# A change to a kernel

A Trainium2 kernel in Tile. Each change is traced through the code before it is run; then its result is given, and at the end why.

## The inputs

From the reference program:

~~~python
D_MODEL = 1024
BATCH = 1
SEQ = 512
DEPTH = 1
CTX_LEN = 256
GRID_W = 64
W_R = 1280
H_R = 5
BW = W_R // H_R
LRU_C = 8.0
CONV_R = 4
CONV_R_LEFT = 2
W_G = 1024
H_G = 8
GC = W_G // H_G
CHUNK = 128
D_FF = 2816
N_MOD = 6
EPS = 1e-6
OFF_RX = 0
OFF_RG = OFF_RX + W_R
OFF_U = OFF_RG + W_R
OFF_V = OFF_U + W_G
OFF_GR = OFF_V + W_G
OFF_GG = OFF_GR + D_MODEL
N_IN = OFF_GG + D_MODEL
_first_inputs = first_inputs
_narrow_inputs = first_inputs
CHUNK_2 = 64
SSM_WIDTH = 512
SSM_GROUP = 16
SSM_GROUPS = SSM_WIDTH // SSM_GROUP
SSM_STATE = 64
DT_MIN = 1e-3
DT_MAX = 1e-1
ATT_HEADS = 8
HEAD_DIM = 128
ATT_WIDTH = ATT_HEADS * HEAD_DIM
Q_BLOCK = 128
N_BRANCHES = 2
IN_SPLITS = (
    SSM_WIDTH,
    SSM_WIDTH + ATT_WIDTH,
    SSM_WIDTH + 2 * ATT_WIDTH,
    SSM_WIDTH + 3 * ATT_WIDTH,
    SSM_WIDTH + 3 * ATT_WIDTH + ATT_HEADS,
    SSM_WIDTH + 3 * ATT_WIDTH + ATT_HEADS + D_MODEL,
)
IN_COLS = SSM_WIDTH + 3 * ATT_WIDTH + ATT_HEADS + N_BRANCHES * D_MODEL
def setup_inputs(seed=0):
    out = dict(first_inputs(seed))
    for name, value in second_inputs(seed + 1).items():
        if name != "x":
            out[name + "_2"] = value
    return out
def setup_inputs(seed=0):
    import zlib
    import numpy as np
    out = dict(_drawn_inputs(seed))
    spreads = {}
    factors = {'mix_norm_g_2': 8.0,
     'ssm_a_re_2': 64.0,
     'ssm_a_im_2': 64.0,
     'ssm_log_step_2': 64.0,
     'ssm_b_re_2': 64.0,
     'ssm_b_im_2': 64.0,
     'ssm_c_re_2': 64.0,
     'ssm_c_im_2': 64.0,
     'fox_forget_bias_2': 4.307,
     'q_norm_g_2': 8.0,
     'k_norm_g_2': 8.0,
     'ffn_norm_g_2': 8.0,
     'peer_w_query_2': 3.311,
     'peer_sub_keys_2': 3.299,
     'peer_u_2': 3.655,
     'peer_v_2': 3.305}
    for name, (base, spread) in spreads.items():
        noise = np.random.default_rng([zlib.crc32(name.encode()), seed]).standard_normal(out[name].shape)
        drawn = base * np.exp(spread * noise) if base else spread * noise
        out[name] = __import__('jax').numpy.asarray(drawn.astype(out[name].dtype))
    for name, factor in factors.items():
        out[name] = (out[name] * factor).astype(out[name].dtype)
    return out
~~~

## The kernel

This version passes the check below. Parts that the changes do not touch are left out, as marked.

~~~python
import math
from contextlib import ExitStack
import numpy as np
import concourse.bass as bass
import concourse.tile as tile
from concourse import mybir
from concourse._compat import with_exitstack
F32 = mybir.dt.float32
F32R = mybir.dt.float32r
BF = mybir.dt.bfloat16
F16 = mybir.dt.float16
I32 = mybir.dt.int32
U32 = mybir.dt.uint32
AF = mybir.ActivationFunctionType
OP = mybir.AluOpType
AX = mybir.AxisListType
PSUM = bass.MemoryType.PSUM
T = 512
TC = 256
D = 1024
KT = D // 128
# ... lines 22 to 32 left out
_PAR = [("cc", 16), ("b_mod", 48), ("g_norm1", 8), ("conv_w", 40), ("conv_b", 10), ("lam", 20),
        ("ba", 20), ("bx", 20), ("g_norm2", 8), ("fcw", 198), ("fcb", 22), ("g_final", 8),
        ("mix_g", 8), ("ffn_g", 8), ("q_g", 1), ("k_g", 1), ("ssm_d", 4),
# ... lines 36 to 42 left out
class Later:
    def __init__(self, nc):
        self.calls = calls = []
        class Engine:
            def __init__(self, eng):
                self.eng = eng
            def __getattr__(self, name):
                return lambda *a, **k: calls.append((getattr(self.eng, name), a, k))
        self.vector, self.scalar, self.sync = Engine(nc.vector), Engine(nc.scalar), Engine(nc.sync)
# ... lines 52 to 56 left out
def tile_kernel(ctx: ExitStack, tc: tile.TileContext, I, out, dump=None, stop=None):
    nc = tc.nc
    dump = dump or (lambda name, ap: None)
    const = ctx.enter_context(tc.tile_pool(name="const", bufs=1))
    wp = ctx.enter_context(tc.tile_pool(name="wp", bufs=1))
    big = ctx.enter_context(tc.tile_pool(name="big", bufs=1))
    dr = ctx.enter_context(tc.tile_pool(name="dr", bufs=1, space=bass.MemoryType.DRAM))
    par = const.tile([128, NPAR], F32, name="par")
    nc.sync.dma_start(par, I["par"])
    def P(name, i=None, n=1):
        o, c = _POFF[name]
        return par[:, o:o + c] if i is None else par[:, o + i:o + i + n]
    jp = const.tile([128, 128], I32, name="jp")
    nc.gpsimd.iota(jp, pattern=[[1, 128]], base=0, channel_multiplier=-1)
    ident = const.tile([128, 128], F32, name="ident")
# ... lines 72 to 79 stand in the diff
    nc.vector.tensor_add(sel2, ident[:, 0:2], ident[:, 32:34])
    nc.vector.tensor_add(sel2, sel2, ident[:, 64:66])
    nc.vector.tensor_add(sel2, sel2, ident[:, 96:98])
    def load_raw(src, n, q=None):
        r = wp.tile([128, 1024], F32, name="raw", tag="raw", bufs=4)
        (q or nc.sync).dma_start(r[:, :n], src)
        return r
    def split_w(raw, n, eng=None):
        hi = wp.tile([128, 1024], F32R, name="whi", tag="whi", bufs=3)
        lo = wp.tile([128, 1024], F32R, name="wlo", tag="wlo", bufs=3)
        nc.scalar.activation(hi[:, :n], raw[:, :n], AF.Copy)
        (eng or nc.vector).tensor_tensor(out=lo[:, :n], in0=raw[:, :n], in1=hi[:, :n].bitcast(F32), op=OP.subtract)
        return hi, lo
    def load_w(src, n=1024, eng=None):
        return split_w(load_raw(src, n), n, eng)
    def mm3(ps, wh, wl, ah, al, first, last):
        nc.tensor.matmul(ps, wh, ah, start=first, stop=False)
        nc.tensor.matmul(ps, wh, al, start=False, stop=False)
        nc.tensor.matmul(ps, wl, ah, start=False, stop=last)
    ahead = {}
    def get_w(name, n, k0=0, k1=KT, eng=None):
        if (name, n, k0) not in ahead:
            ahead[name, n, k0] = load_w(I[name][n][:, k0:k1].rearrange("p k c -> p (k c)"), (k1 - k0) * 128, eng)
        return ahead[name, n, k0]
    def proj(ps, name, n, hi, lo, k0=0, k1=KT, kb=0, start=True, stop=True):
        kg = k1 - k0
        wh, wl = get_w(name, n, k0, k1)
        for k in range(kg):
            s = slice(k * 128, (k + 1) * 128)
            mm3(ps, wh[:, s], wl[:, s], hi[k0 + k - kb], lo[k0 + k - kb],
                start and k == 0, stop and k == kg - 1)
# ... lines 111 to 130 stand in the diff
        nc.vector.reciprocal(r, r)
        return r
    def bcast_tok(wk, psp, r, n):
        nt = n // 128
        dg = wk.tile([128, nt, 128], F32, name="dg", tag="dg", bufs=1)
        pr = psp.tile([128, 512], F32, name="pr", tag="mm")
        for t in range(nt):
            nc.vector.tensor_scalar(dg[:, t], ident, r[:, t:t + 1], None, op0=OP.mult)
            nc.tensor.matmul(pr[:, t * 128:(t + 1) * 128], ones, dg[:, t], start=True, stop=True)
        return pr[:, :n]
    def scaled_split(wk, pr, g, x, hi, lo, n, bias=None):
        t = wk.tile([128, n], F32, name="nt", tag="nt", bufs=2)
        nc.vector.scalar_tensor_tensor(t, pr, g, x, op0=OP.mult, op1=OP.mult)
        if bias is None:
            split_to(hi, lo, t)
        else:
            nc.scalar.activation(hi, t, AF.Identity, bias=bias)
            nc.vector.scalar_tensor_tensor(lo, t, bias, hi.bitcast(F32), op0=OP.add, op1=OP.subtract)
    modx = const.tile([128, 48], F32, name="modx")
    modc = const.tile([128, 16], F32, name="modc")
    cz = const.tile([128, 8, 32], F32, name="cz")
    nc.vector.memset(cz, 0.0)
    nc.scalar.activation(modc, P("cc"), AF.Tanh, scale=0.5)
# ... lines 154 to 161 stand in the diff
                k = 2 * h + j
                g = k % 4
                nc.tensor.matmul(pm[32 * g:32 * g + 32], cz[:, k], raw[:, j * 512:(j + 1) * 512],
                                 start=k < 4, stop=k >= 4)
# ... lines 166 to 173 stand in the diff
        nc.vector.tensor_tensor(out=modx[:, 4 * ch:4 * ch + 4], in0=pt[:, 0:8:2], in1=b, op=OP.add)
        if ch < 4:
            nc.vector.tensor_tensor(out=modc[:, 4 * ch:4 * ch + 4], in0=pt[:, 1:9:2], in1=b, op=OP.add)
    v = [None] * 4
    mid = ctx.enter_context(ExitStack())
    midp = mid.enter_context(tc.tile_pool(name="midp", bufs=1, side="right"))
    psA = mid.enter_context(ExitStack())
    psp = psA.enter_context(tc.tile_pool(name="ps1", bufs=4, space=PSUM))
    ps2 = psA.enter_context(tc.tile_pool(name="ps2", bufs=2, space=PSUM))
    lru = ctx.enter_context(ExitStack())
    ctp = lru.enter_context(tc.tile_pool(name="ctp", bufs=1))
    n1 = lru.enter_context(ExitStack())
    wk = n1.enter_context(tc.tile_pool(name="wk1", bufs=1))
    xt = wk.tile([128, KT, T], F32, name="xt")
    for k in range(0, KT, 4):
# ... lines 189 to 231 stand in the diff
    dump("hxl", hxl)
    if stop == "norm1":
        return
    def log1p_of(dst, e, pool, n, tag):
        z = pool.tile([128, n], F32, name=tag + "z")
        z2 = pool.tile([128, n], F32, name=tag + "w")
        nc.vector.tensor_scalar(z, e, 2.0, None, op0=OP.add)
        nc.vector.reciprocal(z, z)
# ... lines 240 to 246 left out
    sp2 = const.tile([128, 20], F32, name="sp2")
    sp4n = const.tile([128, 20], F32, name="sp4n")
    e1 = const.tile([128, 20], F32, name="e1")
    hba = const.tile([128, 20], F32, name="hba")
    hbx = const.tile([128, 20], F32, name="hbx")
    nc.scalar.activation(e1, P("lam"), AF.Abs)
    nc.scalar.activation(e1, e1, AF.Exp, scale=-1.0)
    log1p_of(sp2, e1, const, 20, "lp")
    nc.vector.tensor_scalar(e1, P("lam"), -1.0, 0.0, op0=OP.mult, op1=OP.max)
# ... lines 256 to 258 left out
    nc.vector.tensor_scalar(hba, P("ba"), 0.5, None, op0=OP.mult)
    nc.vector.tensor_scalar(hbx, P("bx"), 0.5, None, op0=OP.mult)
# ... lines 261 to 263 left out
    lp = lru.enter_context(tc.tile_pool(name="lp", bufs=2, reuse_waits="tile"))
    w0 = {}
    pre = {}
    def lru_w(h):
        w0[h] = load_w(I["w_lru"][h, 0])
    def lru_in(h):
        X = []
        for jt in range(2):
# ... lines 272 to 286 stand in the diff
            nc.gpsimd.memset(pad[:, 774:775], 0.0)
            nc.scalar.activation(pad[:, 2:258], pc[:, :TC], AF.Copy)
            nc.scalar.activation(pad[:, 262:774], px, AF.Copy)
            xr = lp.tile([128, W], F32, name="xr", tag="xr", bufs=4)
            nc.vector.tensor_scalar(xr, pad[:, 0:W], P("conv_w", n), P("conv_b", n), op0=OP.mult, op1=OP.add)
            for k in range(1, 4):
                nc.vector.scalar_tensor_tensor(xr, pad[:, k:k + W], P("conv_w", 10 * k + n), xr,
# ... lines 294 to 296 left out
            split_to(xh, xl, xr)
            X.append((xr, xh, xl))
        return X
    def lru_gates(h, X):
        S = []
        Q = lp.tile([128, 4, W], F32, name="Q", tag="Q", bufs=1)
        for d in range(2):
            wh, wl = load_w(I["w_lru"][h, d]) if d else w0[h]
            for jt in range(2):
                i = 10 * d + 2 * h + jt
                th = []
                for g in range(2):
                    pg = ps2.tile([128, 1024], F32, name="pg")
                    for k in range(2):
                        s = slice((g * 2 + k) * 256 + jt * 128, (g * 2 + k) * 256 + jt * 128 + 128)
                        _, xh, xl = X[k]
                        mm3(pg[:, 512:], wh[:, s], wl[:, s], xh[:, 260:], xl[:, 260:], k == 0, k == 1)
                        mm3(pg[:, 252:512], wh[:, s], wl[:, s], xh[:, :260], xl[:, :260], k == 0, k == 1)
                    t = lp.tile([128, W], F32, name="th1", tag="th1", bufs=3) if g else Q[:, 2 * d + jt]
                    nc.scalar.activation(t, pg[:, 252:], AF.Tanh, scale=0.5, bias=(hba, hbx)[g][:, i:i + 1])
                    th.append(t)
                a = lp.tile([128, W], F32, name="a", tag="a", bufs=4)
                nc.scalar.activation(a, th[0], AF.Exp, scale=sp4n[:, i:i + 1], bias=sp4n[:, i:i + 1])
                nc.scalar.activation(th[0], th[0], AF.Tanh, scale=sp2[:, i:i + 1], bias=sp2[:, i:i + 1])
# ... lines 321 to 323 left out
                S.append((d, 2 * h + jt, a, th[0], b))
        nc.scalar.activation(Q, Q, AF.Sqrt, scale=0.25)
        for d, n, a, q, b in S:
            nc.vector.tensor_tensor(out=b, in0=b, in1=q, op=OP.mult)
            hc, y = q[:, 512:768], q[:, 0:512]
            if d == 0:
                nc.vector.tensor_tensor_scan(out=hc, data0=a[:, :TC], data1=b[:, :TC], initial=0.0,
                                             op0=OP.mult, op1=OP.add)
                nc.vector.tensor_tensor_scan(out=ylru[:, n], data0=a[:, 260:], data1=b[:, 260:],
                                             initial=hc[:, TC - 1:TC], op0=OP.mult, op1=OP.add)
# ... lines 334 to 341 left out
    def v_cols(cv, mid=None):
        wv = [pre.pop(("v", cv))] if ("v", cv) in pre else [v_w(cv, 0)]
        wv.append(v_w(cv, 1))
        for t in range(4):
# ... lines 346 to 351 left out
            for k in range(KT):
                wh, wl = wv[k // 4]
# ... lines 354 to 384 left out
    ps = mid.enter_context(tc.tile_pool(name="psB", bufs=8, space=PSUM, reuse_waits="tile"))
    ck = ctx.enter_context(ExitStack())
    ckp = ck.enter_context(tc.tile_pool(name="ckp", bufs=1, reuse_waits="tile"))
    p2 = mid.enter_context(tc.tile_pool(name="p2", bufs=1, side="right", reuse_waits="tile"))
    def tmp(bufs=3, tag="tmp", dt=F32):
        return p2.tile([128, T], dt, name=tag, tag=tag, bufs=bufs)
    def psm():
        return ps.tile([128, T], F32, name="pmm", tag="mm")
# ... lines 393 to 407 left out
    def s5_consts(nc, wk):
# ... lines 409 to 415 left out
        def ts(o, a, s1, s2, op0, op1=None):
# ... lines 417 to 443 left out
        nc.scalar.activation(hs, th, AF.Sin, scale=0.5)
# ... lines 445 to 463 left out
        pr, pi = cs, sn
# ... lines 465 to 475 left out
        def powers(R, I_, n, pr, pi):
# ... lines 477 to 479 left out
            while w < n:
# ... lines 481 to 485 left out
                pr, pi = qr, qi
                w *= 2
            return pr, pi
        pr, pi = powers(EbR, EbI, 32, pr, pi)
# ... lines 490 to 508 left out
    s5t = s5_tables(s5mx.enter_context(tc.tile_pool(name="s5m", bufs=1, reuse_waits="tile")))
# ... lines 510 to 514 left out
    for n in range(10):
        pr = psm()
# ... lines 517 to 522 left out
    nc.scalar.activation(ss, ss, AF.Sqrt, scale=1.0 / D, bias=epsb)
# ... lines 524 to 527 left out
    for d in range(KT):
        pg = psm()
        proj(pg, "w_gr", d, *hx)
        th = tmp(tag="u", bufs=3)
        nc.scalar.activation(th, pg, AF.Tanh, scale=0.5)
# ... lines 533 to 537 left out
    ygh = p2.tile([128, 10, T], F32R, name="ygh", tag="yh")
    ygl = p2.tile([128, 10, T], F32R, name="ygl", tag="yl")
    for c in range(8):
        pu = psm()
        proj(pu, "w_u", c, *hx)
        u = tmp(tag="u", bufs=3)
        nc.scalar.activation(u, pu, GELU)
        pss = psm()
# ... lines 546 to 548 left out
        y = tmp()
# ... lines 550 to 553 left out
        split_to(ygh[:, c], ygl[:, c], y)
# ... lines 555 to 558 left out
    for d in range(KT):
        s5_go(N_GG)
        if d % 2 == 0:
            t = midp.tile([128, D], F32, name="thg", tag="v", bufs=4)
            thg += [t[:, :T], t[:, T:]]
        pg = psm()
        proj(pg, "w_gg", d, *hx)
        nc.scalar.activation(thg[d], pg, AF.Tanh, scale=0.5)
# ... lines 567 to 570 left out
    for d in range(KT):
        pp = psm()
        proj(pp, "w_pg", d, col(ygh, 8), col(ygl, 8))
        y = tmp()
        nc.vector.scalar_tensor_tensor(y, thg[d], 1.0, pp, op0=OP.add, op1=OP.mult)
        nc.vector.tensor_tensor(out=y, in0=y, in1=m[:, d], op=OP.add)
        split_to(mh[:, d], ml[:, d], y)
    ck.close()
    m2h = const.tile([128, 8], F32, name="m2h")
    nc.vector.tensor_scalar(m2h, modx[:, 16:24], 0.5, None, op0=OP.mult)
    xps = ctx.enter_context(ExitStack())
# ... lines 582 to 592 stand in the diff
    s5x = ctx.enter_context(ExitStack())
    s5p = s5x.enter_context(tc.tile_pool(name="s5p", bufs=1, side="right", reuse_waits="tile"))
    BT = [s5p.tile([128, 4, 128], F32, name=f"BT{i}") for i in range(2)]
    CD = [s5p.tile([128, 16, 32], F32, name=f"CD{i}") for i in range(3)]
    def s5_mats(nc, wk):
        def tt(o, a, b, op):
            nc.vector.tensor_tensor(out=o, in0=a, in1=b, op=op)
        b1 = wk.tile([128, 16, 16], F32, name="b1")
# ... lines 601 to 603 left out
        nc.scalar.dma_start(bre, I["b_re"])
        nc.scalar.dma_start(bim, I["b_im"])
# ... lines 606 to 609 left out
        for i, (xa, xb, op) in enumerate(((bre, bim, OP.subtract), (bim, bre, OP.add))):
# ... lines 611 to 613 left out
            for hf in range(2):
                sl = slice(64 * hf, 64 * hf + 64)
                tt(BD[i][sl, :, 16 * hf:16 * hf + 16], b1[sl], b2[sl], op)
        cc = [wk.tile([128, 16, 16], F32, name=f"cc{i}") for i in range(2)]
        for i, n in enumerate(("c_re", "c_im")):
            nc.scalar.dma_start(cc[i], I[n])
            nc.vector.memset(CD[i], 0.0)
            for hf in range(2):
                sl = slice(64 * hf, 64 * hf + 64)
# ... lines 623 to 625 left out
    def s5_bt(BD, psp):
        for i in range(2):
            pt = psp.tile([128, T], F32, name="pmm", tag="mm")
            for q in range(4):
                nc.tensor.transpose(pt[:, 128 * q:128 * q + 128],
                                    BD[i][:, 4 * q:4 * q + 4].rearrange("p s c -> p (s c)"), ident)
            nc.scalar.activation(BT[i].rearrange("p q c -> p (q c)"), pt, AF.Copy)
    ffn = ctx.enter_context(ExitStack())
    ps = ffn.enter_context(tc.tile_pool(name="psC", bufs=8, space=PSUM, reuse_waits="tile"))
    n2 = ffn.enter_context(ExitStack())
# ... lines 636 to 657 stand in the diff
    NP = 3
    pads = [fp.tile([128, 10, 66], F32, name=f"pad{i}") for i in range(NP)]
    for p in pads:
# ... lines 661 to 668 stand in the diff
        get_w("w_up", min(j + 1, 21))
        o = fp.tile([128, T], F32, name="cv", tag="cv", bufs=3)
        o3 = o.rearrange("p (r c) -> p r c", r=8)
        nc.vector.tensor_scalar(o3, pad[:, 0:8, 0:64], P("fcw", j), P("fcb", j), op0=OP.mult, op1=OP.add)
        for q in range(1, 9):
            nc.vector.scalar_tensor_tensor(o3, pad[:, q // 3:q // 3 + 8, q % 3:q % 3 + 64],
                                           P("fcw", 22 * q + j), o3, op0=OP.mult, op1=OP.add)
        nc.scalar.activation(o, o, GELU)
        return o
    def ffn_v(j, o):
        pv = psm()
        proj(pv, "w_up", 22 + j, *h2)
# ... lines 681 to 683 left out
        split_to(fh, fl, o)
        hid[j] = (fh, fl)
    def ffn_down(k0, kg, d):
        if True:
            pd = psm()
            proj(pd, "w_down", d, [hid[k][0] for k in range(k0, k0 + kg)],
                 [hid[k][1] for k in range(k0, k0 + kg)], k0, k0 + kg, kb=k0)
            nc.vector.scalar_tensor_tensor(x1[:, d], pd, modx[:, 40 + d:41 + d], x1[:, d], op0=OP.mult, op1=OP.add)
    s5x2 = ExitStack()
    s5w = s5x2.enter_context(tc.tile_pool(name="s5w", bufs=1, reuse_waits="tile"))
    later = Later(nc)
    BD = s5_mats(later, s5w)
    downs = []
    o = ffn_g(0)
    for j in range(22):
        o2 = ffn_g(j + 1) if j < 21 else None
        ffn_v(j, o)
        o = o2
        if j >= 1:
            later.run(S5N)
            if not later.calls and BD is not None:
                s5_bt(BD, ps)
                BD = None
        for _ in range(2 if len(downs) > 5 else 1):
            if downs:
                ffn_down(*downs.pop(0))
        if j in FGRP:
            k0 = max([x + 1 for x in FGRP if x < j], default=0)
            downs += [(k0, j + 1 - k0, d) for d in range(KT)]
    if BD is not None:
# ... lines 714 to 751 stand in the diff
    nx.close()
    xps.close()
    hb = (col(hbh, KT), col(hbl, KT))
    if stop == "h":
        return
    mp = b2.enter_context(tc.tile_pool(name="mp", bufs=1, side="right", reuse_waits="tile"))
    uT = mp.tile([128, 4, T], F32, name="uT")
# ... lines 759 to 766 stand in the diff
        pg = psm()
        proj(pg, "w2_gs", d, *hb)
        gsh[d] = mp.tile([128, T], F32, name="gsh", tag="gsh", bufs=3)
        nc.scalar.activation(gsh[d], pg, AF.Tanh, scale=0.5)
    ax = b2.enter_context(ExitStack())
    ac = ax.enter_context(tc.tile_pool(name="ac", bufs=1, reuse_waits="tile"))
    identb = ac.tile([128, 128], BF, name="identb")
# ... lines 774 to 779 left out
    for g in range(4):
        t = ac.tile([128, 128], F32, name=f"selq{g}")
        nc.vector.tensor_copy(t, ident[:, 32 * g:32 * g + 1].to_broadcast([128, 128]))
        selq.append(t)
# ... lines 784 to 792 left out
    nc.vector.tensor_scalar(qg, P("q_g"), 128.0 ** -0.5, None, op0=OP.mult)
    def forget_cum(fcp):
        fr = fcp.tile([128, KT, 8], F32, name="fr")
        nc.scalar.dma_start(fr, I["w2_f"])
# ... lines 797 to 802 left out
        pf = psm()
        for k in range(KT):
            mm3(pf, fh[:, k], fl[:, k], hbh[:, k], hbl[:, k], k == 0, k == KT - 1)
        lg = fcp.tile([128, T], F32, name="lg")
        nc.scalar.activation(lg, pf, AF.Identity, bias=P("f_b"))
        yield
        pt = psm()
        for t in range(4):
            nc.tensor.transpose(pt[:, t * 128:(t + 1) * 128], lg[:, t * 128:(t + 1) * 128], ident)
# ... lines 812 to 817 left out
        nc.scalar.activation(e, e, AF.Exp, scale=-1.0)
# ... lines 819 to 821 left out
        pc = psm()
# ... lines 823 to 835 left out
        pb = ps.tile([128, T], BF, name="pmb", tag="mm")
# ... lines 837 to 840 left out
    sx = b2.enter_context(ExitStack())
    S5 = {"n": 0, "sp": sx.enter_context(tc.tile_pool(name="sp", bufs=1, side="right", reuse_waits="tile"))}
    fcx = ExitStack()
    fc = forget_cum(fcx.enter_context(tc.tile_pool(name="fcp", bufs=1, side="right", reuse_waits="tile")))
# ... lines 845 to 877 left out
        py = S5["py"]
# ... lines 879 to 893 left out
    ap_ = ax.enter_context(tc.tile_pool(name="ap", bufs=1, reuse_waits="tile"))
    def f2(n, bufs, dt=F32):
        return ap_.tile([128, T], dt, name=n, tag=n, bufs=bufs)
    def a_proj(i, j):
# ... lines 898 to 901 left out
        s2 = f2("qs", 2)
# ... lines 903 to 909 left out
        nc.scalar.activation(rs, pa, AF.Sqrt, scale=1.0 / 128, bias=epsb)
        nc.vector.reciprocal(rs, rs)
        return rs
    def a_norm2(raw, rs):
        o = [None] * 4
        for j in (0, 2, 1, 3):
            pb = psm()
# ... lines 917 to 923 left out
    def a_v(i):
# ... lines 925 to 927 left out
        for t in range(4):
            pv = psm()
            ts = slice(t * 128, (t + 1) * 128)
            for k in range(KT):
                wh, wl = wv[k // 4]
# ... lines 933 to 960 left out
    def a_trans(p):
        o = []
        for j in range(4):
            pt = psm()
# ... lines 965 to 972 left out
    def a_gate(h):
        pg = psm()
        proj(pg, "w2_ga", h, *hb)
        tha = mp.tile([128, T], F32, name="tha", tag="gsh", bufs=3)
        nc.scalar.activation(tha, pg, AF.Tanh, scale=0.5)
# ... lines 978 to 989 left out
    pa = psm()
# ... lines 991 to 1010 left out
    for i in range(4):
        p = a_scores(2 * i, QK[0], QK[2])
        if i < 3:
            pa = psm()
# ... lines 1015 to 1032 left out
        if i < 3:
            g0 = a_gate(2 * i + 2)
            a_sums(pa, raw, (2, 3))
            rs = a_norm1(pa)
# ... lines 1037 to 1049 left out
    sx.close()
    gx = b2.enter_context(ExitStack())
    gp = gx.enter_context(tc.tile_pool(name="gp", bufs=1, side="right", reuse_waits="tile"))
    yh = gp.tile([128, 4, T], F32R, name="yh")
    yl = gp.tile([128, 4, T], F32R, name="yl")
    for q in range(4):
        nc.scalar.activation(yT[:, q], yT[:, q], GELU)
        split_to(yh[:, q], yl[:, q], yT[:, q])
    nh = gp.tile([128, KT, T], F32R, name="nh")
    nl = gp.tile([128, KT, T], F32R, name="nl")
    gs_proj(2)
    for d in range(KT):
        wh, wl = load_w(I["w_glu"][d].rearrange("p g k c -> p (g k c)"))
        pp = []
        for g in range(2):
            pz = psm()
            for k in range(4):
                s = slice((4 * g + k) * 128, (4 * g + k) * 128 + 128)
                mm3(pz, wh[:, s], wl[:, s], yh[:, k], yl[:, k], k == 0, k == 3)
            pp.append(pz)
        tg = gp.tile([128, T], F32, name="tg", tag="tg", bufs=2)
        nc.scalar.activation(tg, pp[1], AF.Tanh, scale=0.5)
        nc.vector.scalar_tensor_tensor(tg, tg, 1.0, pp[0], op0=OP.add, op1=OP.mult)
        if d + 3 < KT:
            gs_proj(d + 3)
        nc.vector.scalar_tensor_tensor(tg, gsh[d], 1.0, tg, op0=OP.add, op1=OP.mult)
        nc.vector.scalar_tensor_tensor(tg, m4[:, d], 2.0, tg, op0=OP.mult, op1=OP.add)
        split_to(nh[:, d], nl[:, d], tg)
    xp3s = ctx.enter_context(ExitStack())
# ... lines 1079 to 1089 stand in the diff
        return
    TD = 384
    NTD = TD // 128
    GT = 32
    NTB = TD // GT
    NB = 128
    pe = ctx.enter_context(ExitStack())
    ps = pe.enter_context(tc.tile_pool(name="psE", bufs=8, space=PSUM, reuse_waits="tile"))
    gt = ctx.enter_context(tc.tile_pool(name="gt", bufs=1, side="right", reuse_waits="tile"))
    hN = gt.tile([128, D], F32, name="hN")
    accN = gt.tile([128, D], F32, name="accN")
# ... lines 1101 to 1105 left out
    idxT = gt.tile([128, 128], I32, name="idxT")
    gB = gt.tile([128, D], F32, name="gB", tag="rows", bufs=RB)
    nc.scalar.dma_start(gB, I["ffn_gr"].to_broadcast([128, D]))
    nph = big.tile([128, KT, T], F32R, name="nph", tag="hh")
    npl = big.tile([128, KT, T], F32R, name="npl", tag="hl")
    x3d = dr.tile([NTD, 128, D], F32, name="x3d")
    GD = dr.tile([NTB, 128, 128 * GT], F32, name="GD")
    AJ = 2
# ... lines 1114 to 1123 stand in the diff
        for q in range(2):
            pt = psm()
            for k in range(4):
                nc.tensor.transpose(pt[:, k * 128:(k + 1) * 128], x3[:, 4 * q + k, t * 128:(t + 1) * 128], ident)
            nc.scalar.activation(o[:, q * 512:(q + 1) * 512], pt, AF.Copy)
        if t == NTD:
# ... lines 1130 to 1136 stand in the diff
    rx_ = pe.enter_context(ExitStack())
    rp = rx_.enter_context(tc.tile_pool(name="rp", bufs=1, side="right", reuse_waits="tile"))
    rq_ = pe.enter_context(ExitStack())
    rq = rq_.enter_context(tc.tile_pool(name="rq", bufs=1, side="right", reuse_waits="tile"))
    def rt(n, shape, dt=F32, bufs=1, pool=None):
        return (pool or rp).tile([128] + shape, dt, name=n, tag=n, bufs=bufs)
    sk = rt("sk", [16, 128], pool=rq)
    nc.scalar.dma_start(sk, I["sub_keys"])
# ... lines 1145 to 1154 left out
    def top16(v_, i_, s, s2):
        nc.vector.max(v_[:, 0:8], s)
        nc.vector.max_index(out=i_[:, 0:8], in_max=v_[:, 0:8], in_values=s)
        nc.vector.match_replace(out=s2, in_to_replace=v_[:, 0:8], in_values=s, imm_value=-3.4e38)
        nc.vector.max(v_[:, 8:16], s2)
        nc.vector.max_index(out=i_[:, 8:16], in_max=v_[:, 8:16], in_values=s2)
    def query(hc):
        for x in range(hc, hc + 2):
            get_w(*(("w_query", x) if x < 16 else ("peer_u", x - 16)))
        pq = psm()
        proj(pq, "w_query", hc, *np2)
        qT = rt("qT", [T], bufs=2, pool=rq)
        nc.scalar.activation(qT, pq, AF.Copy)
        return hc, qT
    def scores(hc, qT):
        pc = psm()
        for t in range(4):
            nc.tensor.matmul(pc[:, t * 128:(t + 1) * 128], qT[:, t * 128:(t + 1) * 128], sk[:, hc],
                             start=True, stop=True)
        sc = rt("sc", [T], bufs=3, pool=rq)
        nc.scalar.activation(sc, pc, AF.Copy)
        for t in (3, 0, 1, 2):
            top16(VAL[:, t, hc], IDX[:, t, hc], sc[:, t * 128:(t + 1) * 128],
                  rt("s2", [128], bufs=2, pool=rq))
    def choose(t):
# ... lines 1180 to 1243 left out
        pt = psm()
# ... lines 1245 to 1254 left out
    def g_mm(tb, q, G, o1, oa, ob):
        pg = psm()
# ... lines 1257 to 1281 left out
    def route():
# ... lines 1283 to 1285 left out
        rg = rx_.enter_context(tc.tile_pool(name="rg", bufs=1, side="right", reuse_waits="tile"))
# ... lines 1287 to 1315 left out
    def by_token():
        nc.vector.tensor_copy(idf_, idx)
        pt = psm()
# ... lines 1319 to 1348 left out
    class Fill:
        def __init__(self, gen):
            self.gen, self.due, self.done = gen, 0.0, False
# ... lines 1352 to 1359 left out
    up = ctx.enter_context(tc.tile_pool(name="up", bufs=1, reuse_waits="tile"))
# ... lines 1361 to 1380 left out
    for jg in range(NB // AJ):
        kept = AJ * jg >= NB - NKEEP
        if kept:
            if keepp is None:
                R.run(1000)
                rx_.close()
                keepp = ctx.enter_context(tc.tile_pool(name="keep", bufs=1, reuse_waits="tile"))
                vp = ctx.enter_context(tc.tile_pool(name="vp", bufs=1, side="right", reuse_waits="tile"))
# ... lines 1389 to 1392 left out
        for jj in range(AJ):
            j = AJ * jg + jj
            pu = psm()[:, :TD]
# ... lines 1396 to 1412 left out
    ps = ctx.enter_context(tc.tile_pool(name="psF", bufs=8, space=PSUM, reuse_waits="tile"))
    act = None
    due = []
    acc = [[ps.tile([128, 512], F32, name=f"acc{t}{q}", bufs=1) for q in range(2)] for t in range(NTD)]
# ... lines 1417 to 1439 left out
    for n in range(NB):
        while len(due) < 3 and n + len(due) < NB:
            due.append(v_in(n + len(due)))
        if 56 <= n < 56 + 8 * NTD and n % 8 == 0:
            t = n // 8 - 7
            if t == 0:
                x3 = big.tile([128, NTD, D], F32, name="x3b", tag="hh")
# ... lines 1447 to 1528 left out
def kernel(**inputs):
# ... lines 1530 to 1535 left out
    I = {n: nc.dram_tensor(f"in_{n}_dram", a.shape, mybir.dt.from_np(a.dtype), kind="ExternalInput").ap()
# ... lines 1537 to 1542 left out
~~~

## The check

Each version is built for the chip and then run in the instruction-level simulator with its race detector on. The run must end, and the outputs must be finite and agree with the reference within bounds. A version can fail by a data race, a semaphore race, a deadlock, NaN or inf, wrong values, a read of memory that it has not written, or a refusal by the build. The simulator fills memory that was never written with NaN and refuses most reads of bytes that still belong to an earlier tile. Tile gives a tile its slot at its first write; tiles of one tag take their slots in the order in which the code first writes them, while other ready work may be reordered; a deadlock over slots is found when the kernel is built.

## Change 1, to the kernel above

~~~diff
--- before.py
+++ after.py
@@ -72,8 +72,9 @@
     nc.vector.tensor_scalar(ident, jp, 0.0, None, op0=OP.is_equal)
     ones = const.tile([128, 128], F32, name="ones")
     nc.vector.memset(ones, 1.0)
-    c32 = const.tile([128, 2], F32, name="c32")
-    nc.vector.memset(c32, 1.0 / (32 * D))
+    cD = const.tile([128, 2], F32, name="cD")
+    nc.vector.memset(cD, 1.0 / D)
+    junk = const.tile([128, 1], F32, name="junk")
     epsb = const.tile([128, 1], F32, name="epsb")
     nc.vector.memset(epsb, EPS)
     sel2 = const.tile([128, 2], F32, name="sel2")
@@ -111,20 +112,24 @@
     def split_to(hi, lo, src):
         nc.scalar.activation(hi, src, AF.Copy)
         nc.vector.tensor_tensor(out=lo, in0=src, in1=hi.bitcast(F32), op=OP.subtract)
-    def colsum(ps, sqs, n):
-        K = len(sqs)
-        for k in range(K):
-            g = k % 4
-            nc.tensor.matmul(ps[32 * g:32 * g + 32, :n], ones[:, :32], sqs[k], start=k < 4, stop=k >= K - 4)
-    def tok_mean(wk, psp, sqs, n, tag):
-        pa = psp.tile([128, 512], F32, name="pa", tag="mm")
-        colsum(pa, sqs, n)
-        s = wk.tile([128, n], F32, name="ssum", tag="ssum", bufs=1)
-        nc.scalar.activation(s, pa[:, :n], AF.Copy)
-        pb = psp.tile([128, 512], F32, name="pb", tag="mm")
-        for t in range(n // 128):
-            nc.tensor.matmul(pb[:, 2 * t:2 * t + 2], s[:, t * 128:(t + 1) * 128], c32, start=True, stop=True)
-        return pb[:, 0:2 * (n // 128):2]
+    class SumSq:
+        def __init__(self, pool, n, tag, sqtag="sq", bufs=2, acc=None):
+            self.pool, self.n, self.sqtag, self.bufs, self.k = pool, n, sqtag, bufs, 0
+            self.acc = pool.tile([128, n], F32, name=tag, tag=tag, bufs=1) if acc is None else acc
+        def add(self, src, eng=None, scale=1.0):
+            if self.k == 0:
+                nc.scalar.activation(self.acc, src, AF.Square, scale=scale)
+            else:
+                s = self.pool.tile([128, self.n], F32, name=self.sqtag, tag=self.sqtag, bufs=self.bufs)
+                nc.scalar.activation(s, src, AF.Square, scale=scale)
+                (eng or nc.vector).tensor_tensor(out=self.acc, in0=self.acc, in1=s, op=OP.add)
+            self.k += 1
+        def mean(self, pb):
+            for t in range(self.n // 128):
+                nc.tensor.matmul(pb[:, 2 * t:2 * t + 2], self.acc[:, t * 128:(t + 1) * 128], cD, start=True, stop=True)
+            return pb[:, 0:2 * (self.n // 128):2]
+    def sqrt_table():
+        nc.scalar.activation(junk, epsb, AF.Sqrt)
     def rstd_of(wk, mean, n, tag):
         r = wk.tile([128, n // 128], F32, name=tag, tag=tag, bufs=1)
         nc.scalar.activation(r, mean, AF.Sqrt, bias=epsb)
@@ -154,8 +159,8 @@
     nc.vector.tensor_scalar(modc, modc, 0.5, 0.5, op0=OP.mult, op1=OP.add)
     nc.vector.tensor_tensor(out=cz[:, :, 0:2], in0=modc.rearrange("p (k t) -> p k t", t=2),
                             in1=P("cc").rearrange("p (k t) -> p k t", t=2), op=OP.mult)
-    def mod_a(psp, wk, ch, mbufs=2, whole=None):
-        pm = psp.tile([128, 512], F32, name="pm", tag="mm")
+    def mod_a(psp, wk, ch, mbufs=2, whole=None, wide=None):
+        pm = wide.tile([128, 1024], F32, name="pg")[:, :512] if wide else psp.tile([128, 512], F32, name="pm", tag="mm")
         for h in range(4):
             raw = whole[:, 2 * h:2 * h + 2].rearrange("p k c -> p (k c)") if whole is not None else load_raw(I["w_mod"][ch][:, 2 * h:2 * h + 2].rearrange("p k c -> p (k c)"), 1024)
             for j in range(2):
@@ -166,8 +171,8 @@
         s = wk.tile([128, 512], F32, name="ms", tag="ms", bufs=mbufs)
         nc.scalar.activation(s, pm, AF.Copy)
         return s
-    def mod_b(psp, s, ch):
-        pt = psp.tile([128, 512], F32, name="pt", tag="mm")
+    def mod_b(psp, s, ch, wide=None):
+        pt = wide.tile([128, 1024], F32, name="pg") if wide else psp.tile([128, 512], F32, name="pt", tag="mm")
         for j in range(4):
             nc.tensor.matmul(pt[:, 2 * j:2 * j + 2], s[:, j * 128:(j + 1) * 128], sel2, start=True, stop=True)
         b = P("b_mod", 4 * ch, 4)
@@ -189,43 +194,63 @@
         nc.sync.dma_start(xt[:, k:k + 4], I["x"][:, k:k + 4])
     ct = wk.tile([128, KT, TC], F32, name="ct")
     nc.sync.dma_start(ct, I["ctx"])
-    wm = []
-    for ch in range(4):
-        t = wk.tile([128, 8, 512], F32, name="wm", tag="wm", bufs=2)
+    wm = {}
+    rraw = []
+    for ch in (2, 0, 3, 1):
+        wm[ch] = wk.tile([128, 8, 512], F32, name="wm", tag="wm", bufs=2)
         for q in range(2):
-            nc.sync.dma_start(t[:, 4 * q:4 * q + 4], I["w_mod"][ch][:, 4 * q:4 * q + 4])
-        wm.append(t)
-    def sq_of(src, n):
-        s = wk.tile([128, n], F32, name="sq", tag="sq", bufs=4)
-        nc.scalar.activation(s, src, AF.Square)
-        return s
-    mx = tok_mean(wk, psp, [sq_of(xt[:, k], T) for k in range(KT)], T, "sx")
-    rx = rstd_of(wk, mx, T, "rx")
-    mc = tok_mean(wk, psp, [sq_of(ct[:, k], TC) for k in range(KT)], TC, "sc")
-    rc = rstd_of(wk, mc, TC, "rc")
+            nc.sync.dma_start(wm[ch][:, 4 * q:4 * q + 4], I["w_mod"][ch][:, 4 * q:4 * q + 4])
+        if ch == 0:
+            rraw = [load_raw(I["w_rx"][n].rearrange("p k c -> p (k c)"), 1024) for n in range(2)]
+    sx, sc = SumSq(wk, T, "sx"), SumSq(wk, TC, "sc", "sqc")
+    for k in range(KT):
+        sx.add(xt[:, k])
+    rx = rstd_of(wk, sx.mean(psp.tile([128, 512], F32, name="pb", tag="mm")), T, "rx")
+    for k in range(KT):
+        sc.add(ct[:, k], nc.gpsimd)
+    rc = rstd_of(wk, sc.mean(psp.tile([128, 512], F32, name="pb", tag="mm")), TC, "rc")
     prx = bcast_tok(wk, psp, rx, T)
+    for k in range(KT):
+        nc.vector.tensor_tensor(out=xt[:, k], in0=xt[:, k], in1=prx, op=OP.mult)
     prc = bcast_tok(wk, psp, rc, TC)
     for k in range(KT):
-        nc.vector.tensor_tensor(out=xt[:, k], in0=xt[:, k], in1=prx, op=OP.mult)
         nc.vector.tensor_tensor(out=ct[:, k], in0=ct[:, k], in1=prc, op=OP.mult)
-    s = [mod_a(psp, wk, ch, whole=wm[ch]) for ch in range(2)]
-    for ch in range(4):
-        mod_b(psp, s[ch], ch)
-        if ch < 2:
-            s.append(mod_a(psp, wk, ch + 2, whole=wm[ch + 2]))
+    rxw = [split_w(r, 1024) for r in rraw]
     A1 = const.tile([128, 8], F32, name="A1")
     A1c = const.tile([128, 8], F32, name="A1c")
-    nc.vector.scalar_tensor_tensor(A1, modx[:, 8:16], 1.0, P("g_norm1"), op0=OP.add, op1=OP.mult)
-    nc.vector.scalar_tensor_tensor(A1c, modc[:, 8:16], 1.0, P("g_norm1"), op0=OP.add, op1=OP.mult)
     hxh = big.tile([128, KT, T], F32R, name="hxh", tag="hh")
     hxl = big.tile([128, KT, T], F32R, name="hxl", tag="hl")
     hch = ctp.tile([128, KT, TC], F32R, name="hch")
     hcl = ctp.tile([128, KT, TC], F32R, name="hcl")
-    for k in range(KT):
-        for x, hi, lo, A, B in ((xt, hxh, hxl, A1, modx), (ct, hch, hcl, A1c, modc)):
-            t = wk.tile([128, T], F32, name="nt", tag="nt", bufs=2)[:, :x.shape[2]]
-            nc.vector.tensor_scalar(t, x[:, k], A[:, k:k + 1], B[:, k:k + 1], op0=OP.mult, op1=OP.add)
-            split_to(hi[:, k], lo[:, k], t)
+    def h_tiles(k0):
+        s = slice(k0, k0 + 4)
+        nc.vector.scalar_tensor_tensor(A1[:, s], modx[:, 8 + k0:12 + k0], 1.0, P("g_norm1", k0, 4), op0=OP.add, op1=OP.mult)
+        nc.vector.scalar_tensor_tensor(A1c[:, s], modc[:, 8 + k0:12 + k0], 1.0, P("g_norm1", k0, 4), op0=OP.add, op1=OP.mult)
+        for k in range(k0, k0 + 4):
+            for x, hi, lo, A, B in ((xt, hxh, hxl, A1, modx), (ct, hch, hcl, A1c, modc)):
+                t = wk.tile([128, T], F32, name="nt", tag="nt", bufs=2)[:, :x.shape[2]]
+                nc.vector.tensor_scalar(t, x[:, k], A[:, k:k + 1], B[:, k:k + 1], op0=OP.mult, op1=OP.add)
+                split_to(hi[:, k], lo[:, k], t)
+    rxp = []
+    def rx_mm(k0, k1):
+        if not rxp:
+            rxp.extend(psp.tile([128, 512], F32, name=n, tag="mm") for n in ("px", "pc", "px", "pc"))
+        for k in range(k0, k1):
+            s = slice(k * 128, (k + 1) * 128)
+            for i, (wh, wl) in enumerate(rxw):
+                mm3(rxp[2 * i], wh[:, s], wl[:, s], hxh[:, k], hxl[:, k], k == 0, k == KT - 1)
+                mm3(rxp[2 * i + 1][:, :TC], wh[:, s], wl[:, s], hch[:, k], hcl[:, k], k == 0, k == KT - 1)
+    s_ = [mod_a(psp, wk, ch, whole=wm[ch]) for ch in (2, 0)]
+    for x, ch in zip(s_, (2, 0)):
+        mod_b(psp, x, ch)
+    h_tiles(0)
+    rx_mm(0, 2)
+    s_ = [mod_a(psp, wk, ch, whole=wm[ch], wide=ps2) for ch in (3, 1)]
+    rx_mm(2, 3)
+    for x, ch in zip(s_, (3, 1)):
+        mod_b(psp, x, ch, wide=ps2)
+    h_tiles(4)
+    rx_mm(3, KT)
     dump("modx", modx[:, :16])
     dump("modc", modc)
     dump("hxh", hxh)
@@ -272,15 +297,18 @@
             if jt and h:
                 lru_w(h - 1)
             n = 2 * h + jt
-            wh, wl = pre.pop(n) if n in pre else load_w(I["w_rx"][n].rearrange("p k c -> p (k c)"))
-            if n == 1:
+            if h == 0:
+                px, pc = rxp.pop(0), rxp.pop(0)
+            else:
+                wh, wl = pre.pop(n) if n in pre else load_w(I["w_rx"][n].rearrange("p k c -> p (k c)"))
+                px = psp.tile([128, 512], F32, name="px", tag="mm")
+                pc = psp.tile([128, 512], F32, name="pc", tag="mm")
+                for k in range(KT):
+                    s = slice(k * 128, (k + 1) * 128)
+                    mm3(px, wh[:, s], wl[:, s], hxh[:, k], hxl[:, k], k == 0, k == KT - 1)
+                    mm3(pc[:, :TC], wh[:, s], wl[:, s], hch[:, k], hcl[:, k], k == 0, k == KT - 1)
+            if n == 0:
                 pre[2] = load_w(I["w_rx"][2].rearrange("p k c -> p (k c)"))
-            px = psp.tile([128, 512], F32, name="px", tag="mm")
-            pc = psp.tile([128, 512], F32, name="pc", tag="mm")
-            for k in range(KT):
-                s = slice(k * 128, (k + 1) * 128)
-                mm3(px, wh[:, s], wl[:, s], hxh[:, k], hxl[:, k], k == 0, k == KT - 1)
-                mm3(pc[:, :TC], wh[:, s], wl[:, s], hch[:, k], hcl[:, k], k == 0, k == KT - 1)
             pad = lp.tile([128, W + 3], F32, name="pad", tag="pad", bufs=2)
             nc.gpsimd.memset(pad[:, 0:2], 0.0)
             nc.gpsimd.memset(pad[:, 258:262], 0.0)
@@ -582,11 +610,18 @@
     xp = xps.enter_context(tc.tile_pool(name="xp", bufs=1, reuse_waits="tile"))
     x1 = xp.tile([128, KT, T], F32, name="x1", tag="x")
     nc.scalar.dma_start(x1, I["x"])
+    s2 = SumSq(p2, T, "u", "tmp", 3, tmp(tag="u"))
     for d in range(KT):
         pp = psm()
         proj(pp, "w_out", d, col(mh, 8), col(ml, 8))
+        get_w(*(("w_out", d + 1) if d < KT - 1 else ("w_up", 0)))
         nc.vector.scalar_tensor_tensor(x1[:, d], pp, m2h[:, d:d + 1], x1[:, d], op0=OP.mult, op1=OP.add)
+        if d == KT - 1:
+            get_w("w_up", 1)
+            sqrt_table()
+        s2.add(x1[:, d], nc.gpsimd if d < KT - 1 else nc.vector)
     dump("x1", x1)
+    r1 = rstd_of(const, s2.mean(psm()), T, "r1")
     mid.close()
     if stop == "x1":
         return
@@ -636,22 +671,21 @@
     n2p = n2.enter_context(tc.tile_pool(name="n2p", bufs=1, reuse_waits="tile"))
     A2 = const.tile([128, 8], F32, name="A2")
     nc.vector.scalar_tensor_tensor(A2, modx[:, 32:40], 1.0, P("g_norm2"), op0=OP.add, op1=OP.mult)
-    def sq_tiles(wk, x, n=T):
-        r = []
-        for k in range(KT):
-            s = wk.tile([128, n], F32, name="sq", tag="sq", bufs=4)
-            nc.scalar.activation(s, x[:, k], AF.Square)
-            r.append(s)
-        return r
     h2h = big.tile([128, KT, T], F32R, name="h2h", tag="hh")
     h2l = big.tile([128, KT, T], F32R, name="h2l", tag="hl")
     ms = [mod_a(ps, n2p, 10), mod_a(ps, n2p, 11)]
-    r1 = rstd_of(n2p, tok_mean(n2p, ps, sq_tiles(n2p, x1), T, "n2"), T, "r1")
+    pr = bcast_tok(n2p, ps, r1, T)
     mod_b(ps, ms[0], 10)
     mod_b(ps, ms[1], 11)
-    pr = bcast_tok(n2p, ps, r1, T)
+    pg01 = [psm(), psm()]
+    def two(k, ps2, name, ns, hi, lo):
+        for p, n in zip(ps2, ns):
+            wh, wl = get_w(name, n)
+            s = slice(k * 128, (k + 1) * 128)
+            mm3(p, wh[:, s], wl[:, s], hi[:, k], lo[:, k], k == 0, k == KT - 1)
     for k in range(KT):
         scaled_split(n2p, pr, A2[:, k:k + 1], x1[:, k], h2h[:, k], h2l[:, k], T, bias=modx[:, 24 + k:25 + k])
+        two(k, pg01, "w_up", (0, 1), h2h, h2l)
     h2 = (col(h2h, KT), col(h2l, KT))
     n2.close()
     fp = ffn.enter_context(tc.tile_pool(name="fp", bufs=1, side="right", reuse_waits="tile"))
@@ -661,8 +695,11 @@
         nc.gpsimd.memset(p, 0.0)
     hid = {}
     def ffn_g(j):
-        pg = psm()
-        proj(pg, "w_up", j, *h2)
+        if j < 2:
+            pg = pg01[j]
+        else:
+            pg = psm()
+            proj(pg, "w_up", j, *h2)
         pad = pads[j % NP]
         nc.scalar.activation(pad[:, 1:9, 1:65], pg.rearrange("p (r c) -> p r c", r=8), AF.Copy)
         get_w("w_up", 22 + max(j - 1, 0))
@@ -714,38 +751,49 @@
         later.run(10000)
         s5_bt(BD, ps)
     s5x2.close()
-    for d in downs:
-        ffn_down(*d)
+    nx = ctx.enter_context(ExitStack())
+    np_ = nx.enter_context(tc.tile_pool(name="np", bufs=1, reuse_waits="tile"))
+    gf, mg = P("g_final"), P("mix_g")
+    gfm = const.tile([128, 8], F32, name="gfm")
+    nc.vector.tensor_tensor(out=gfm, in0=gf, in1=mg, op=OP.mult)
+    sa, sb = SumSq(np_, T, "sa"), SumSq(np_, T, "sb")
+    for n, (k0, kg, d) in enumerate(downs):
+        ffn_down(k0, kg, d)
+        if n < len(downs) - 1:
+            get_w("w_down", downs[n + 1][2], downs[n + 1][0], downs[n + 1][0] + downs[n + 1][1])
+        else:
+            get_w("w2_u", 0)
+            get_w("w2_u", 1)
+            sqrt_table()
+        if k0 + kg == 22:
+            sa.add(x1[:, d], nc.gpsimd if d < KT - 1 else nc.vector)
+            sb.add(x1[:, d], scale=gf[:, d:d + 1])
     dump("x2", x1)
+    mean1, mean2 = sa.mean(psm()), sb.mean(psm())
+    r1, r2, r12 = (const.tile([128, 4], F32, name=n) for n in ("f1", "f2", "f12"))
+    nc.scalar.activation(r1, mean1, AF.Sqrt, bias=epsb)
+    nc.vector.reciprocal(r1, r1)
+    nc.vector.tensor_tensor(out=r2, in0=r1, in1=r1, op=OP.mult)
+    nc.vector.tensor_tensor(out=r2, in0=r2, in1=mean2, op=OP.mult)
+    nc.scalar.activation(r2, r2, AF.Sqrt, bias=epsb)
+    nc.vector.reciprocal(r2, r2)
+    nc.vector.tensor_tensor(out=r12, in0=r1, in1=r2, op=OP.mult)
     ffn.close()
     if stop == "x2":
         return
     x2d = dr.tile([128, KT, T], F32, name="x2d")
     b2 = ctx.enter_context(ExitStack())
     ps = b2.enter_context(tc.tile_pool(name="psD", bufs=8, space=PSUM, reuse_waits="tile"))
-    nx = ctx.enter_context(ExitStack())
-    np_ = nx.enter_context(tc.tile_pool(name="np", bufs=1, reuse_waits="tile"))
-    gf, mg = P("g_final"), P("mix_g")
-    sa = sq_tiles(np_, x1)
-    mean1 = tok_mean(np_, ps, sa, T, "f1")
-    sb = []
-    for k in range(KT):
-        t = np_.tile([128, T], F32, name="sqg", tag="sqg", bufs=4)
-        nc.scalar.activation(t, x1[:, k], AF.Square, scale=gf[:, k:k + 1])
-        sb.append(t)
-    mean2 = tok_mean(np_, ps, sb, T, "f2")
-    r1 = rstd_of(np_, mean1, T, "r1")
-    q2 = np_.tile([128, 4], F32, name="q2")
-    nc.vector.tensor_tensor(out=q2, in0=r1, in1=r1, op=OP.mult)
-    nc.vector.tensor_tensor(out=q2, in0=q2, in1=mean2, op=OP.mult)
-    r2 = rstd_of(np_, q2, T, "r2")
+    pr12 = bcast_tok(np_, ps, r12, T)
     pr1 = bcast_tok(np_, ps, r1, T)
-    pr2 = bcast_tok(np_, ps, r2, T)
     hbh = big.tile([128, KT, T], F32R, name="hbh", tag="hh")
     hbl = big.tile([128, KT, T], F32R, name="hbl", tag="hl")
+    pu01 = [psm(), psm()]
+    for k in range(KT):
+        scaled_split(np_, pr12, gfm[:, k:k + 1], x1[:, k], hbh[:, k], hbl[:, k], T)
+        two(k, pu01, "w2_u", (0, 1), hbh, hbl)
     for k in range(KT):
         nc.vector.scalar_tensor_tensor(x1[:, k], pr1, gf[:, k:k + 1], x1[:, k], op0=OP.mult, op1=OP.mult)
-        scaled_split(np_, pr2, mg[:, k:k + 1], x1[:, k], hbh[:, k], hbl[:, k], T)
     nc.scalar.dma_start(x2d, x1)
     dump("h", hbh)
     dump("hl", hbl)
@@ -759,8 +807,11 @@
     yT = uT
     m4 = mp.tile([128, KT, T], F32, name="m4")
     def u_proj(n):
-        pu = psm()
-        proj(pu, "w2_u", n, *hb)
+        if n < 2:
+            pu = pu01[n]
+        else:
+            pu = psm()
+            proj(pu, "w2_u", n, *hb)
         nc.scalar.activation(uT[:, n], pu, AF.Copy)
     gsh = {}
     def gs_proj(d):
@@ -1079,11 +1130,17 @@
     xp3 = xp3s.enter_context(tc.tile_pool(name="xp3", bufs=1, reuse_waits="tile"))
     x3 = xp3.tile([128, KT, T], F32, name="x3")
     nc.scalar.dma_start(x3, x2d)
+    s3 = SumSq(gp, T, "s3")
     for d in range(KT):
         pp = psm()
         proj(pp, "w2_out", d, col(nh, KT), col(nl, KT))
+        get_w(*(("w2_out", d + 1) if d < KT - 1 else ("w_query", 0)))
         nc.vector.scalar_tensor_tensor(x3[:, d], pp, 0.25, x3[:, d], op0=OP.mult, op1=OP.add)
+        if d == KT - 1:
+            sqrt_table()
+        s3.add(x3[:, d], nc.gpsimd if d < KT - 1 else nc.vector)
     dump("x3", x3)
+    r3 = rstd_of(const, s3.mean(psm()), T, "r3")
     b2.close()
     s5x.close()
     if stop == "x3":
@@ -1114,10 +1171,6 @@
     AD = dr.tile([(NB - NKEEP) // AJ, 128, AJ * TD], F32, name="AD")
     n3s = ctx.enter_context(ExitStack())
     n3 = n3s.enter_context(tc.tile_pool(name="n3", bufs=1, reuse_waits="tile"))
-    r3 = rstd_of(n3, tok_mean(n3, ps, sq_tiles(n3, x3), T, "n3"), T, "r3")
-    pr = bcast_tok(n3, ps, r3, T)
-    for k in range(KT):
-        scaled_split(n3, pr, P("ffn_g", k), x3[:, k], nph[:, k], npl[:, k], T)
     np2 = (col(nph, KT), col(npl, KT))
     def rows_of_x3(t):
         o = accN if t == NTD else n3.tile([128, D], F32, name="x3T", tag="x3T", bufs=2)
@@ -1130,7 +1183,11 @@
             nc.vector.scalar_tensor_tensor(hN, accN, r3[:, t:t + 1], gB, op0=OP.mult, op1=OP.mult)
         else:
             nc.scalar.dma_start(x3d[t], o)
-    for t in (NTD, *range(NTD)):
+    rows_of_x3(NTD)
+    pr = bcast_tok(n3, ps, r3, T)
+    for k in range(KT):
+        scaled_split(n3, pr, P("ffn_g", k), x3[:, k], nph[:, k], npl[:, k], T)
+    for t in range(NTD):
         rows_of_x3(t)
     n3s.close()
     xp3s.close()
~~~

### Trace

1. Hunks in order.
 - Constants: `c32` becomes `cD` (1/D); `junk` [128,1] is new.
 - Helpers: `colsum`/`tok_mean` become `SumSq` (an SBUF accumulator) and `sqrt_table`.
 - `mod_a`/`mod_b`: a `wide` option takes tile `pg` of `ps2`.
 - Norm1: order of `wm`, `rraw`, `SumSq` tiles, `h_tiles`, `rx_mm` holding four `mm` tiles in `rxp`.
 - `lru_in`: head 0 pops `rxp`; `pre[2]` is loaded at n = 0.
 - `w_out` loop: prefetch, sum of squares in `p2`, `r1` in `const`.
 - Norm2: `two` runs `w_up` 0 and 1 into `pg01`; `ffn_g` uses it.
 - Down tail: `np_` opens before `ffn.close()`, `sa`/`sb`, `r1`, `r2`, `r12`, `pu01`; `u_proj` uses it.
 - `w2_out` loop: `s3` in `gp`, `r3` in `const`; row transposes reordered.

2. Is the mean right? `add` squares k=0 into `acc` and adds k=1..7. `mean` multiplies `acc[:, t*128:(t+1)*128]` (stationary, [128 features, 128 tokens]) by `cD`, so row = token, value = sum over 128 partitions / 1024. The old path spread sums over 32 replicated rows, hence 1/(32·D); the new one has none. Columns 0:8:2 (T) or 0:4:2 (TC) are all written. Each matmul has `start=True` on its own columns and nothing accumulates later in that bank, so the clearing of has_written bits that the Trainium skill's PSUM page describes does no harm.

3. Engine legality. The GpSimd adds take `acc` and `s`, both SBUF. `src` is x1, x3 or ct, in SBUF, and is read by ScalarE. `r2 = r2*mean2` has one PSUM input, in keeping with that page's limit of one PSUM tensor input to VectorE. `sb.add(..., scale=gf[:, d:d+1])` is the [128,1] scale that the removed code used as well. `sqrt_table` reads `epsb`, set by memset. Legal.

4. Norm1 inputs. `wm` slots: ch 2 and 0 take two; ch 3 waits for mod_a(2), ch 1 for mod_a(0). On the sync queue both `rraw` loads stand before ch 3, so `rxw` does not sit behind that wait. mod_a(2) reads only `cz` and `wm[2]`. No cycle.

5. Which modulation columns does each `h_tiles` read? h_tiles(0): `modx[:, 8:12]` comes from ch 2, shifts 0..3 from ch 0; both `mod_b` calls precede it. h_tiles(4): 12:16 from ch 3, 4..7 from ch 1; both precede it. `P("g_norm1", k0, 4)` gives columns k0..k0+3. `modc` follows the same columns since all four ch are below 4. `prx` is applied to xt and `prc` to ct before the h_tiles calls. Every byte is written before its read.

6. PSUM of norm1. `psp` has 4 one-bank slots of tag `mm`; `ps2` has 2 slots of [128,1024] F32, two banks each: 8 banks. Would `name="pg"` assigned to `pm` or `pt` open a new tag and overflow? Tiles such as `t = ac.tile(..., name=f"selq{g}")` in a bufs=1 pool are all kept alive in a list, which works only if the name is the tag. So `pg` is the existing tag.
 `rxp` creates px, pc, px, pc, and `rx_mm` at k=0 writes them in that order (i=0: px, pc; i=1: px, pc). Earlier `mm` tiles (two pb, prx, prc, two pm, two pt) all have their readers before. All four slots are then held until `lru_in(0)`.
 Does anything in between want `mm`? mod_a and mod_b for 3 and 1 use `wide=ps2`; each `ps2` tile is freed by `activation(s, pm)` or the modc add. `ms` has 2 slots: the third waits for mod_b(2), already issued. No slot deadlock.

7. Accumulation of `rxp`. k runs 0,1 then 2 then 3..7; start at k==0, stop at k==7, each group alone in its bank. Intervening matmuls go to other banks, so no bits are cleared. For pc only `:TC` is written and `pad` reads `pc[:, :TC]`.

8. Weight slots `whi`/`wlo`, 3 each. rxw[0], rxw[1], then `pre[2]` at n=0: three. n=1 loads nothing. n=2 pops `pre[2]`; at jt=1 with h=1 `lru_w(0)` takes rxw[0]'s slot, whose last matmul is in `rx_mm(3, KT)`. The `raw` tag has 4 slots, two used early. Heads rise: `if jt and h: lru_w(h - 1)` and `pre[2]` fit only that order. Closed.

9. `w_out` loop. d=0: proj loads w_out 0, prefetch w_out 1. d=3: prefetch of w_out 4 takes w_out 1's slot, whose proj is issued. d=7: live are w_out 7, w_up 0, w_up 1, exactly 3. `s2.acc` is `tmp(tag="u")`, one of 3 slots, and squares use `tmp`, 3 slots; the earlier users of both precede. `s2.mean(psm())` and `r1` stand before `mid.close()`, and `r1` lies in `const`, so it survives.

10. Norm2. mod_a 10 and 11 use `raw` only, so w_up 0/1 stay. psC tiles: two pm, pr, two pt, two pg01 = 7 of 8. `two(k)` follows `scaled_split` of the same k, so h2h[:, k] is written. `ffn_g(0)`: get_w(w_up 22) takes w_out 7's slot; w_up 1 is present. `ffn_g(1)`: w_up 2 takes w_up 0's slot, done in `two`. `ffn_v(0)` uses 22; `ffn_g(2)` uses 2. `pg01[1]` is kept one trip; the other `psm` calls have spare slots.

11. Down tail. `get_w("w_down", d', k0', k0'+kg')` gives the key (name, d', k0') that `proj` asks for. Last trip: w_down, w2_u 0, w2_u 1 = 3 slots. `if k0 + kg == 22` holds for the group appended at j=21, after that trip's pops, so all eight d are in the tail in order 0..7 and x1[:, d] is final. `sa`, `sb` therefore start at k=0 and reach 8. FGRP itself is left out; without 21 in it the passing code would never apply the last rows.

12. Does the fused norm equal the old one? Old: h = x·r1·gf, r2 = rsqrt(r1²·mean(gf²x²)+eps), hb = h·r2·mg. New: `r12 = r1*r2`, `gfm = gf*mg`, hb = x·r12·gfm. Equal up to rounding. The in-place x1 update comes after all `scaled_split` reads, and x2d is stored after it. `mean1` and `mean2` are read before `ffn.close()`.

13. Pool order and space. `np_` (left) opens after `s5x2.close()`; fp is `side="right"`, n2p is closed. ffn.close frees psC and fp; np_ stays above xp until `nx.close()`, then `xps.close()`. The order is LIFO on each side.
 Space: np_ now is sa 2 + sb 2 + sq 4 + dg 2 + nt 4 = 14 KiB, beside fp, where s5w's printed tiles (b1, bre, bim, cc) already stood beside fp; the rest of s5w, fp's `hid` tiles and the s5 tables are left out, so no total can be formed. wk1 shrinks (sq 8 + ssum 2 against 9 KiB). `gp` grows by 6 KiB, after the attention work; that total cannot be formed either.

14. `w2_out` loop. d=7: live are w2_out 7 and w_query 0; `query(0)` finds w_query 0 and loads 1. `r3` is in `const` and is computed before `b2.close()`. `rows_of_x3(NTD)` reads x3 and r3, both complete, and `scaled_split` does not alter x3. nph takes `hh` after hbh's readers. Closed.

15. Removed names. `tok_mean`, `sq_tiles`, `sq_of`, `c32`: every printed user is changed. Left-out lines cannot be judged. `s2`, `sx`, `f2` are rebound later without a closure over the old value in the printed lines.

16. Weighing. No fault was found in order, slots, banks or values. The riskiest new access is the four `mm` tiles held across mod_a/mod_b of ch 3 and 1; `wide=ps2` closes it. Next are w2_u 0/1 held across the norm, where `whi` has exactly three slots, closed because nothing loads weights between. The remaining doubt is SBUF space for np_ beside fp and for gp. The forecast is a pass.

Verdict before the run: it passes the check (chance of passing: 84 in 100).

### Result

The version passed the check. It also gave the right result on a Trainium2 chip.

## Why change 1 passed

A near version was refused by the build:

~~~text
ValueError: Not enough space for pool "wk1" with 107.0625 kb per partition, max_allocated=0 in MemoryType.SB. There was 75.84375 kb per partition left
  Pool allocated at kernel.py:191
  line 1597, in kernel: tile_kernel(tc, I, out)
~~~

From that version to this one:

~~~diff
--- before.py
+++ after.py
@@ -198,5 +198,5 @@
     rraw = []
     for ch in (2, 0, 3, 1):
-        wm[ch] = wk.tile([128, 8, 512], F32, name="wm", tag="wm", bufs=4)
+        wm[ch] = wk.tile([128, 8, 512], F32, name="wm", tag="wm", bufs=2)
         for q in range(2):
             nc.sync.dma_start(wm[ch][:, 4 * q:4 * q + 4], I["w_mod"][ch][:, 4 * q:4 * q + 4])
~~~

A narrow printed place is SBUF for pool `wk1`, and `wm[ch] = wk.tile([128, 8, 512], F32, name="wm", tag="wm", bufs=2)` keeps it inside.

Per partition, in KiB: `xt` 16, `ct` 8, `wm` 2 × 16 = 32, `sx` 2, `sc` 1, `sq` 4, `sqc` 2, `dg` 2, `ms` 4, `nt` 4, and `rx` and `rc` at 32 bytes each. That is 75.0625. With `bufs=4`, `wm` takes 64 and the sum is 107.0625, the message's figure. It reports 75.84375 left, so two slots fit with 800 bytes over. The rule, that a pool needs the sum of its tags times their `bufs`, comes from the language's tag rule and the message.

The change helped make that room: `sx`, `sc`, `sq` and `sqc` take 9 KiB where four `sq` slots and `ssum` took 10, while seven small `const` tiles cost 224 bytes.

Two slots also suffice for order. `for ch in (2, 0, 3, 1)` loads in the order `mod_a` consumes, and both `rraw` loads stand before the third `wm` tile on the sync queue. The four `rxp` tiles fill tag `mm`, and `wide=ps2` keeps the later `mod_a` and `mod_b` off it. Dropping `wide=ps2` was not run.

The trace in hindsight. The forecast was right. One remark in step 15 is false, without effect: in the printed lines `f2` is not rebound, since `def f2` is its only binding and the diff uses "f2" only as a tile name, and the later `s2` is a local or a parameter of nested functions; of the three names only `sx` is rebound. Steps 4, 6 and 8 decided it: two `wm` slots refilled in consumption order, `wide=ps2` while `rxp` holds all four `mm` slots, three weight slots.

Step 13 recounts correctly, 10 KiB removed against 9 added in `wk1`, but formed no total and left out the seven new `const` tiles. The message shows that pool within 800 bytes of its limit, while step 16 placed the space doubt at `np_` and `gp` only. The pass settles that both of those fit.

Step 11 rested on the unseen `FGRP`, step 8 on head order inferred from `lru_w(h - 1)`, step 15 on unprinted users of removed names.

To carry over. When a change rearranges a working pool and adds persistent constants, sum the pool's tags times `bufs` in bytes and count the new constants against the room left. Then check that the few slots which fit are refilled in the order their readers release them.
